# A change to a kernel

A Trainium2 kernel in raw Bass. Each change is traced through the code before it is run; then its result is given, and at the end why.

## The inputs

From the reference program:

~~~python
D_MODEL = 1024
BATCH = 1
SEQ = 256
DEPTH = 2
FOX_HEADS = 8
FOX_HEAD_DIM = 64
FOX_WIDTH = FOX_HEADS * FOX_HEAD_DIM
MLA_HEADS = 8
MLA_NOPE_DIM = 64
MLA_ROPE_DIM = 32
MLA_V_DIM = 64
MLA_WIDTH = MLA_HEADS * MLA_V_DIM
D_MIX = FOX_WIDTH + MLA_WIDTH
Q_LORA_RANK = 256
KV_LORA_RANK = 128
ROPE_THETA = 10000.0
IN_WIDTH = 3 * FOX_WIDTH + FOX_HEADS + Q_LORA_RANK + KV_LORA_RANK + MLA_ROPE_DIM
Q_BLOCK = 128
N_GROUPS = 8
EXPERTS_PER_GROUP = 4
N_EXPERTS = N_GROUPS * EXPERTS_PER_GROUP
TOP_K_IN_GROUP = 2
D_EXPERT = 256
EXPERT_BLOCK = 128
NORM_EPS = 1e-6
MIX_WIDTH = D_MODEL // 2
RET_HEAD_DIM = 128
RET_HEADS = MIX_WIDTH // RET_HEAD_DIM
RET_CHUNK = 128
ROPE_BASE = 10000.0
RWKV_HEAD_DIM = 64
RWKV_HEADS = MIX_WIDTH // RWKV_HEAD_DIM
DECAY_LORA = 64
AAA_LORA = 64
GATE_LORA = 128
CONV_WIDTH = 3
N_BRANCHES = 3
RET_COLS = 4 * MIX_WIDTH
RWKV_COLS = 3 * MIX_WIDTH + DECAY_LORA + AAA_LORA + GATE_LORA
CONV_COLS = 3 * MIX_WIDTH
N_GROUPS_2 = 4
TOP_K = 2
def setup_inputs(seed=0):
    out = dict(first_inputs(seed))
    for name, value in second_inputs(seed + 1).items():
        if name != "x":
            out[name + "_2"] = value
    return out
def setup_inputs(seed=0):
    import zlib
    import numpy as np
    out = dict(_drawn_inputs(seed))
    spreads = {}
    factors = {'q_norm': 2.889,
     'norm1_g_2': 3.206,
     'norm2_g_2': 3.994,
     'final_norm_g_2': 8.601,
     'b_ada_2': 2.672,
     'b_gate_2': 8.0,
     'ret_gn_g_2': 8.0,
     'rwkv_k_k_2': 17.804,
     'rwkv_gn_g_2': 29.979,
     'b_router_group_2': 22.755,
     'b_router_expert_2': 7.081}
    for name, (base, spread) in spreads.items():
        noise = np.random.default_rng([zlib.crc32(name.encode()), seed]).standard_normal(out[name].shape)
        drawn = base * np.exp(spread * noise) if base else spread * noise
        out[name] = __import__('jax').numpy.asarray(drawn.astype(out[name].dtype))
    for name, factor in factors.items():
        out[name] = (out[name] * factor).astype(out[name].dtype)
    return out
~~~

## The kernel

This version passes the check below. Parts that the changes do not touch are left out, as marked.

~~~python
from contextlib import ExitStack
import numpy as np
import concourse.bass as bass
from concourse import mybir
F32 = mybir.dt.float32
I32 = mybir.dt.int32
ALU = mybir.AluOpType
ACT = mybir.ActivationFunctionType
AX = mybir.AxisListType.X
P = 128
L = 2
T = 256
TT = T // P
D = 1024
KT = D // P
# ... lines 16 to 31 left out
RING = 6
SLOT = 4096
# ... lines 34 to 52 left out
        freq = np.float32(10000.0) ** (-np.arange(half, dtype=np.float32) / np.float32(half))
        put(f"freq{half}", np.tile(freq.astype(np.float32)[None, :], (P, 1)))
    lg = np.log1p(-np.exp2(-5.0 - np.arange(RH, dtype=np.float32))).astype(np.float32)
    rel = (p[None, :] - p[:, None]).astype(np.float32)
    scale = np.float32(P ** -0.5)
    put("ret_in", np.stack([np.where(rel >= 0, np.exp(lg[h] * np.maximum(rel, 0)), 0) * scale for h in range(RH)], 1))
    put("ret_k", np.exp(lg[None, :] * (P - 1 - p[:, None])) * scale)
    put("ret_q", np.exp(lg[None, :] * (p[:, None] + 1.0)))
    same = p[:, None] // CH == p[None, :] // CH
    put("before", same & (p[:, None] < p[None, :]))
    put("upto", same & (p[:, None] <= p[None, :]))
    put("after", same & (p[:, None] > p[None, :]))
    put("chunk", p[:, None] // CH == np.arange(NCH)[None, :])
    put("iota", np.tile(np.arange(1.0, 33.0)[None, :], (P, 1)))
    put("start", np.tile((np.arange(T) % CH == 0)[None, :], (P, 1)))
    put("inner", np.tile((np.arange(T) % CH != 0)[None, :], (P, 1)))
    return np.ascontiguousarray(np.concatenate(cols, 1))
CONST_TABLE = constants()
VEC1, VEC2, VECG = {}, {}, {}
VEC1_PARTS = [("attn_norm", 8), ("q_norm", 2), ("kv_norm", 1), ("fox_out_norm", 4), ("mla_out_norm", 4), ("ffn_norm", 8)]
VEC2_PARTS = [("norm1_g_2", 8), ("norm2_g_2", 8), ("b_ada_2", 48), ("ret_gn_g_2", 4), ("rwkv_mu_2", 14), ("rwkv_w0_2", 4),
              ("rwkv_a0_2", 4), ("rwkv_k_k_2", 4), ("rwkv_k_a_2", 4), ("rwkv_r_k_2", 4), ("rwkv_gn_g_2", 4),
              ("conv_w_2", 12), ("b_gate_2", 24)]
VECG_PARTS = [("final_norm", 8), ("final_norm_g_2", 8)]
for _table, _parts in ((VEC1, VEC1_PARTS), (VEC2, VEC2_PARTS), (VECG, VECG_PARTS)):
    _at = 0
    for _name, _n in _parts:
        _table[_name] = (_at, _at + _n)
        _at += _n
N1 = sum(n for _, n in VEC1_PARTS)
N2 = sum(n for _, n in VEC2_PARTS)
NV = sum(n for _, n in VECG_PARTS)
R1_N, R2_N = NG1 + NE, NG2 + NE
# ... lines 86 to 92 stand in the diff
    with ctx:
        def sb(name, shape, dt=F32):
            return ctx.enter_context(nc.sbuf_tensor(name, shape, dt))
        owners, layer_sems = [ctx], []
        def sem(name):
            s = owners[-1].enter_context(nc.semaphore(name))
            layer_sems.append(s)
            return s
        def step(eng, s):
            count = [0]
            def run(ins):
                count[0] += 1
                ins.then_inc(s, 1)
                eng.wait_ge(s, count[0])
            return run
        ring = sb("ring", [P, RING, SLOT])
        hT = sb("hT", [P, KT, T])
        xnT = sb("xnT", [P, KT, T])
        cst = sb("cst", [P, CONST_TABLE.shape[1]])
        vec = sb("vec", [P, max(N1, N2)])
        vecg = sb("vecg", [P, NV])
        row = sb("row", [1, 64])
        small = sb("small", [P, SMALL1])
        rope_tab = sb("rope_tab", [P, 2, TT, ROPE // 2])
        ret_tab = sb("ret_tab", [P, 2, TT, P // 2])
        arena = sb("arena", [P, 17920])
        mod = sb("mod", [P, 6 * KT])
        mod_sums = sb("mod_sums", [P, L, 6 * KT])
        gains = sb("gains", [P, 2, KT])
        offs = sb("offs", [P, 112], I32)
        meta = sb("meta", [P, 2], I32)
        spare = sb("spare", [P, 2])
        pc = sb("pc", [P, MT, TT * NCH])
        bank = [ctx.enter_context(nc.psum_tensor(f"bank{i}", [P, 512], F32)) for i in range(8)]
# ... lines 127 to 138 left out
        def ar(at, *shape, n=P):
            size = int(np.prod(shape))
            v = arena[0:n, at:at + size]
            if len(shape) == 2:
                v = v.rearrange("p (a b) -> p a b", a=shape[0])
            if len(shape) == 3:
                v = v.rearrange("p (a b c) -> p a b c", a=shape[0], b=shape[1])
            return v
        sets = [dict(loaded=[sem(f"w_loaded{i}_{s}") for s in range(RING)], used=sem(f"w_used{i}"), vec_in=sem(f"vec_in{i}")) for i in range(2)]
        turn = [0]
        def w_loaded(s):
            return sets[turn[0]]["loaded"][s]
        def w_used():
            return sets[turn[0]]["used"]
        def load(sp, n, src, width=SLOT):
            if n >= RING:
                sp.wait_ge(w_used(), n - RING + 1)
            sp.dma_start(ring[:, n % RING, 0:width], src).then_inc(w_loaded(n % RING), 16)
        def load_early(sp, n, src, width=SLOT):
            sp.dma_start(ring[:, n, 0:width], src).then_inc(sets[1 - turn[0]]["loaded"][n], 16)
        def arrived(pe, n):
            pe.wait_ge(w_loaded(n % RING), 16 * (n // RING + 1))
        def chunk(n, kt, width):
            return ring[:, n % RING, 0:kt * width].rearrange("p (k w) -> p k w", k=kt)
        def vectors_early(sp, model, l, i):
            vec_in = sets[i]["vec_in"]
            if model == 1:
                parts = ((vec[:, 0:N1], "vec1"), (row[:, 0:HEADS], "row1"), (small[:], "small1"))
            else:
                parts = ((vec[:, 0:N2], "vec2"), (row[:, 0:R2_N], "row2"), (small[:, 0:SMALL2], "small2"))
            for dest, name in parts:
                sp.dma_start(dest, dram[name][l]).then_inc(vec_in, 16)
        def first_chunks(model, l):
            if model == 1:
                return [(dram["w_in1"][l, n], SLOT) for n in range(3)] + [(dram["w_rest1"][l], KT * REST)] + [(dram["w_o1"][l, n], SLOT) for n in range(2)]
            return [(dram["w_conv2"][l, n], SLOT) for n in range(3)] + [(dram["w_in2"][l, n + 4], SLOT) for n in range(3)]
# ... lines 175 to 193 stand in the diff
            s_dve = sem("setup_dve")
            angles = sem("angles_ready")
            pos_i = arena[:, 0:2 * TT].bitcast(I32)
            pos_f = ar(8, 2 * TT)
            turns = ar(16, 2, TT, 80)
            turns_i = arena[:, 400:400 + 320].bitcast(I32)
            ang = ar(800, 2, TT, 80)
            ang2 = ar(1200, 2, TT, 80)
            neg = ar(1600, 2, TT, 80)
            half = (ROPE // 2, P // 2)
            with nc.Block() as block:
                @block.sync
                def _(sp):
                    sp.dma_start(cst[:], dram["consts"]).then_inc(in_loaded, 16)
                    sp.dma_start(hT[:], dram["x"]).then_inc(x_loaded, 16)
                    sp.dma_start(vecg[:], dram["vecg"]).then_inc(in_loaded, 16)
                    sp.dma_start(pos_i[:, 0:TT], dram["positions"]).then_inc(in_loaded, 16)
                    sp.dma_start(pos_i[:, TT:2 * TT], dram["positions_2"]).then_inc(in_loaded, 16)
                    sp.dma_start(c_all, dram["c_row"]).then_inc(c_loaded, 16)
                    vectors_early(sp, 1, 0, 0)
                    for n, (src, width) in enumerate(first_chunks(1, 0)[0:4]):
                        load(sp, n, src, width)
                @block.vector
                def _(dve):
                    then = step(dve, s_dve)
                    dve.wait_ge(in_loaded, 64)
                    then(nc.vector.tensor_copy(pos_f, pos_i))
                    for a in (ang, ang2):
                        then(nc.vector.memset(a, 0.0))
                    for w in range(2):
                        for t in range(TT):
                            then(nc.vector.tensor_scalar(ang[:, w, t, 0:half[w]], K(f"freq{half[w]}"),
# ... lines 226 to 249 left out
                def _(act):
                    act.wait_ge(c_loaded, 16)
                    nc.scalar.activation(c_all, c_all, ACT.Silu)
# ... lines 253 to 259 left out
        def norm_sems(tag):
            return tuple(sem(f"{tag}_{n}") for n in ("added", "sq", "sum", "root"))
        def norm_squares(act, sems, b, known=False):
            added, sq_ready, sum_ready, root_ready = sems
# ... lines 264 to 269 left out
            nc.scalar.activation(rstd, b[:, 0:T], ACT.Sqrt, scale=1.0 / D, bias=EPS).then_inc(root_ready, 1)
        def norm_sums(pe, sems, b, ks=range(KT)):
            added, sq_ready, sum_ready, root_ready = sems
# ... lines 273 to 276 left out
                    last.then_inc(sum_ready, 1)
        def norm_rstd(dve, sems):
            added, sq_ready, sum_ready, root_ready = sems
            dve.wait_ge(root_ready, 1)
            nc.vector.reciprocal(rstd, rstd)
        def norm_scale(dve, scaled, gain, dest):
            for k in range(KT):
                last = nc.vector.scalar_tensor_tensor(dest[:, k, :], hT[:, k, :], gain[:, k:k + 1], rstd, ALU.mult, ALU.mult)
                if scaled is not None:
                    last.then_inc(scaled, 1)
        def norm_shift(act, scaled, shifted, shift):
            for k in range(KT):
                act.wait_ge(scaled, k + 1)
                nc.scalar.activation(xnT[:, k, :], xnT[:, k, :], ACT.Identity, bias=shift[:, k:k + 1]).then_inc(shifted, 1)
        fqT, fkT = ar(0, 4, T), ar(1024, 4, T)
        fv = ar(2048, TT, MW)
        rest = ar(3072, TT, REST)
        latn = ar(3920, TT, QR + KVR)
        cqT, ckvT = ar(4688, 2, T), ar(5200, T)
        qS = ar(5456, TT, HEADS * QKD).rearrange("p t (h d) -> p t h d", d=QKD)
        kS = ar(6992, TT, HEADS * QKD).rearrange("p t (h d) -> p t h d", d=QKD)
        vS = ar(8528, TT, MW)
        qmT, kmT = ar(9552, HEADS, T, n=QKD), ar(11600, HEADS, T, n=QKD)
        mixT = ar(13648, KT, T)
        lf = ar(15696, TT, HEADS)
        uq = small[:, 0:2 * UQ_N].rearrange("p (k n) -> p k n", k=2)
        ukv = small[:, 2 * UQ_N:2 * UQ_N + UKV_N]
        wr1 = small[:, 2 * UQ_N + UKV_N:SMALL1].rearrange("p (k n) -> p k n", k=KT)
        def moe1_chunk(l, n):
            return dram["w_exp1"][l, n - MOE1]
        def project1(l, ada):
            scaled = sem("n1a_scaled")
            places = (4096, 8192)
# ... lines 310 to 317 stand in the diff
                    for n in range(MOE1, MOE1 + 4):
                        load(sp, n, moe1_chunk(l, n))
                @block.tensor
                def _(pe):
                    for n in range(2):
                        arrived(pe, n)
                        w = chunk(n, KT, MW)
                        for j in range(4):
                            for k in range(KT):
                                if n == 0 and j == 0:
                                    pe.wait_ge(scaled, k + 1)
                                last = nc.tensor.matmul(bank[2 * n + j // 2][:, T * (j % 2):T * (j % 2) + T], w[:, k, P * j:P * j + P],
                                                        xnT[:, k, :], start=k == 0, stop=k == KT - 1)
                        last.then_inc(w_used(), 1)
                    for n, width in ((2, MW), (3, REST)):
                        arrived(pe, n)
                        w = chunk(n, KT, width)
                        for t in range(TT):
                            o = bank[2 * n + t]
                            for k in range(KT):
                                last = nc.tensor.matmul(o[:, 0:width], xnT[:, k, P * t:P * t + P], w[:, k, :],
                                                        start=k == 0, stop=k == KT - 1)
                                if k == 0 and n == 3:
                                    nc.tensor.matmul(o[:, 0:HEADS], K("ones", 1), row[0:1, 0:HEADS], start=False, stop=False)
                        last.then_inc(w_used(), 1)
                dests = [fqT[:, 0:2], fqT[:, 2:4], fkT[:, 0:2], fkT[:, 2:4], fv[:, 0], fv[:, 1], rest[:, 0], rest[:, 1]]
                @block.scalar
                def _(act):
                    for b in (0, 2, 4, 6):
                        act.wait_ge(w_used(), b // 2 + 1)
                        nc.scalar.copy(dests[b], bank[b][:, 0:REST if b == 6 else 512])
                @block.vector
                def _(dve):
                    dve.wait_ge(sets[turn[0]]["vec_in"], 48)
# ... lines 352 to 359 stand in the diff
            for o, a, b in ((tmp[0], x1, cos), (tmp[1], x2, sin), (tmp[2], x2, cos)):
                nc.vector.tensor_tensor(o, a, b, ALU.mult)
            then(nc.vector.tensor_tensor(tmp[3], x1, sin, ALU.mult))
            nc.vector.tensor_tensor(x1, tmp[0], tmp[1], ALU.subtract)
            then(nc.vector.tensor_tensor(x2, tmp[2], tmp[3], ALU.add))
        def latents():
            sq_ready, ms_ready, root_ready, lat_ready, turned, lat_T, q_ready, kv_ready, kv_ready2, q_in_sbuf, forget_e, forget_l = (
                sem(f"lat_{n}") for n in ("sq", "ms", "root", "lat", "turned", "T", "q", "kv", "kv2", "qsb", "fe", "fl"))
            s_dve = sem("lat_dve")
            junk = ar(9552, QR)
            ss = ar(15712, 4)
            e = ar(15720, TT, HEADS)
            kr = rest[:, :, REST - ROPE:REST]
            kr1, kr2 = kr[:, :, 0:ROPE // 2], kr[:, :, ROPE // 2:ROPE]
            tmp = [ar(9900 + 256 * i, TT, HEADS * ROPE // 2).rearrange("p t (h d) -> p t h d", h=HEADS) for i in range(4)]
            tmpk = [ar(9900 + 32 * i, TT, ROPE // 2) for i in range(4)]
            fl = rest[:, :, 0:HEADS]
            with nc.Block() as block:
                @block.scalar
                def _(act):
                    for i in range(4):
                        t, lo, n = i % 2, (HEADS, HEADS + QR)[i // 2], (QR, KVR)[i // 2]
                        nc.scalar.activation(junk[:, 0:n], rest[:, t, lo:lo + n], ACT.Square, accum_out=ss[:, i:i + 1]).then_inc(sq_ready, 1)
                        act.wait_ge(sq_ready, i + 1)
                    act.wait_ge(ms_ready, 1)
                    nc.scalar.activation(ss, ss, ACT.Sqrt).then_inc(root_ready, 1)
                    act.wait_ge(forget_e, 1)
                    nc.scalar.activation(e, e, ACT.Exp, scale=-1.0).then_inc(forget_l, 1)
                    act.wait_ge(forget_l, 1)
                    nc.scalar.activation(e, e, ACT.Ln, bias=1.0).then_inc(forget_l, 1)
                    for t in range(TT):
                        act.wait_ge(q_ready, t + 1)
                        for g in range(2):
# ... lines 393 to 443 left out
        def turn_qk():
            turned = sem("qk_turned")
# ... lines 446 to 464 left out
        def attention():
            NH = 2 * HEADS
            COLS = P + T
            z_free, decay_ready, scores_ready, z_ready, top_ready, e_ready, r_ready, p_ready, p_turned, pT_ready, out_ready, out_taken = (
                sem(f"att_{n}") for n in ("zfree", "decay", "scores", "z", "top", "e", "r", "p", "turned", "pT", "out", "taken"))
            s_dve = sem("att_dve")
# ... lines 471 to 485 left out
            with nc.Block() as block:
# ... lines 487 to 555 left out
                        if i < NH:
                            softmax(i)
                        if 1 <= i <= NH:
                            finish(i - 1)
                        if i + 2 < HEADS:
                            decays(i + 2)
                        if i >= 4 and i % 2 == 0:
                            take((i - 4) // 2)
                @block.scalar
                def _(act):
                    def exps(h):
                        act.wait_ge(top_ready, h + 1)
                        for t, (a, b) in enumerate(parts):
                            nc.scalar.activation(zb[h % 3][:, a:b], zb[h % 3][:, a:b], ACT.Exp, bias=top[h % 2][:, t:t + 1],
                                                 accum_out=tot[h % 2][:, t:t + 1]).then_inc(e_ready, 1)
                    def to_sbuf(h):
                        act.wait_ge(p_turned, h + 1)
                        if h >= 2:
                            act.wait_ge(out_ready, h - 1)
                        nc.scalar.copy(pT[h % 2], bank[2 + h % 2][:, 0:COLS]).then_inc(pT_ready, 1)
                    for i in range(NH + 1):
                        if i < NH:
                            exps(i)
                        if i >= 1:
                            to_sbuf(i - 1)
        def head_rms_out(l, ada):
            sq_ready, sums_ready, log_ready, rstd_ready, mix_ready, proj_ready = (
                sem(f"mix_{n}") for n in ("sq", "sums", "log", "rstd", "ready", "proj"))
            norms = norm_sems("n1b")
            heads = ar(4096, KT, T)
            places = (0, 6144)
            out_bank = lambda j: bank[(4, 5, 6, 7, 1, 2, 3, 4)[j]]
            gain = vec[:, VEC1["fox_out_norm"][0]:VEC1["mla_out_norm"][1]]
# ... lines 589 to 596 stand in the diff
                def _(act):
                    nc.scalar.preload_act_table_set("natural_log_exp_and_others")
                    for b in range(4):
                        act.wait_ge(sums_ready, b + 1)
                        nc.scalar.activation(heads[:, 2 * b:2 * b + 2, :], bank[b][:, :].rearrange("p (a t) -> p a t", a=2), ACT.Ln, scale=1.0 / HD, bias=EPS).then_inc(log_ready, 1)
                        act.wait_ge(log_ready, b + 1)
                        nc.scalar.activation(heads[:, 2 * b:2 * b + 2, :], heads[:, 2 * b:2 * b + 2, :], ACT.Exp, scale=-0.5).then_inc(rstd_ready, 1)
                    norm_squares(act, norms, bank[0])
                @block.tensor
                def _(pe):
                    for b in range(4):
                        pe.wait_ge(sq_ready, b + 1)
                        nc.tensor.matmul(bank[b][:, :], K("blk64"), heads[:, 2 * b:2 * b + 2, :], start=True, stop=True).then_inc(sums_ready, 1)
                    for n in range(4, 6):
                        arrived(pe, n)
                        w = chunk(n, KT, MW)
                        for j in range(4):
                            if n == 5 and j == 3:
                                pe.wait_ge(norms[0], 1)
                            for k in range(KT):
                                if n == 4 and j == 0:
                                    pe.wait_ge(mix_ready, k + 1)
                                last = nc.tensor.matmul(out_bank(4 * (n - 4) + j)[:, 0:T], w[:, k, P * j:P * j + P], mixT[:, k, :],
                                                        start=k == 0, stop=k == KT - 1)
                            last.then_inc(w_used() if j == 3 else proj_ready, 1)
                            if n == 5 and j >= 2:
                                norm_sums(pe, norms, bank[0], range(4 * (j - 2), 4 * (j - 2) + 4))
                @block.vector
                def _(dve):
                    for b in range(4):
                        nc.vector.tensor_tensor(heads[:, 2 * b:2 * b + 2, :], mixT[:, 2 * b:2 * b + 2, :], mixT[:, 2 * b:2 * b + 2, :], ALU.mult).then_inc(sq_ready, 1)
                    for j in range(KT):
                        dve.wait_ge(rstd_ready, j // 2 + 1)
                        nc.vector.scalar_tensor_tensor(mixT[:, j, :], mixT[:, j, :], gain[:, j:j + 1], heads[:, j, :], ALU.mult,
                                                       ALU.mult).then_inc(mix_ready, 1)
# ... lines 632 to 639 stand in the diff
                                dve.wait_ge(w_used(), n + 1)
                            nc.vector.tensor_tensor(hT[:, j, :], hT[:, j, :], out_bank(j)[:, 0:T], ALU.add).then_inc(norms[0], 1)
                    norm_rstd(dve, norms)
        qt, kt_, vt = (ar(1024 * i, TT, MW) for i in range(3))
        sgT = ar(3072, MT, T)
        mixed = ar(4096, 14, T)
        rT, kT, vT = (ar(4096 + 1024 * i, MT, T) for i in range(3))
        lowT = ar(7168, 2, T)
        convT = [ar(7680 + 1024 * i, MT, T) for i in range(3)]
        y_ret, y_rwkv, y_conv = (ar(10752 + 1024 * i, MT, T) for i in range(3))
        lora_wa, lora_g = small[:, 0:MW], small[:, MW:2 * MW]
        wr2 = small[:, 2 * MW:2 * MW + KT * R2_N].rearrange("p (k n) -> p k n", k=KT)
        def load2(sp, l, n):
            if n < RWKV:
                load(sp, n, dram["w_conv2"][l, n - CONV])
            elif n < LORA:
                load(sp, n, dram["w_in2"][l, n - RWKV + 4])
            elif n == LORA:
                load(sp, n, dram["w_low2"][l], KT * 2 * P)
            elif n < MERGE:
                load(sp, n, dram["w_in2"][l, n - RET])
            elif n < OUT2:
                load(sp, n, dram["w_merge2"][l, n - MERGE])
            elif n < MOE2:
                load(sp, n, dram["w_o2"][l, n - OUT2])
            else:
                load(sp, n, dram["w_exp2"][l, n - MOE2])
        qd, kd = ar(15872, RH, P), ar(16384, RH, P)
        def halves(x):
            v = x.rearrange("p t (h d) -> p t h d", h=RH)
            return v[:, :, :, 0:64], v[:, :, :, 64:P]
        def project2(l):
            s_dve = sem("p2_dve")
            before = ar(13824, 14, T)
            mu, cw = V2("rwkv_mu_2"), V2("conv_w_2")
            taken = [sem("p2_act_taken"), sem("p2_dve_taken")]
            scaled, shifted = sem("n2a_scaled"), sem("n2a_shifted")
# ... lines 677 to 687 left out
            with nc.Block() as block:
                @block.sync
                def _(sp):
                    for n in range(RING, MERGE + RING):
# ... lines 692 to 724 left out
                def _(dve):
# ... lines 726 to 757 left out
                    then(nc.vector.tensor_tensor(mod[:], mod_sums[:, l, :], V2("b_ada_2"), ALU.add))
# ... lines 759 to 772 left out
        def retention(l):
            turned, qk_ready, s_ready, st_ready, o_ready, o_taken = (sem(f"ret_{n}") for n in ("turned", "qk", "s", "st", "o", "taken"))
# ... lines 775 to 818 left out
        def head_norm(tag, y, sq, sums, n, eps, gain, finish):
            mean_ready, flat, sq_ready, var_ready, log_ready, rstd_ready = (sem(f"{tag}_{x}") for x in ("mean", "flat", "sq", "var", "log", "rstd"))
            s_dve = sem(f"{tag}_dve")
# ... lines 822 to 860 left out
        def rwkv_inputs():
            low_ready, lora_ready, s_ready, a_ready, kk_ready, sq_ready, ss_ready, ms_ready, log_ready, kn_ready, cum_ready, ex_in, rk_ready, rk_sum = (
                sem(f"wkv_{n}") for n in ("low", "lora", "s", "a", "kk", "sq", "ss", "ms", "log", "kn", "cum", "exin", "rk", "rksum"))
            s_dve = sem("wkv_dve")
# ... lines 865 to 870 left out
            with nc.Block() as block:
                @block.scalar
                def _(act):
                    nc.scalar.preload_act_table(ACT.Sigmoid)
                    nc.scalar.activation(lowT[0:64, 0, :], lowT[0:64, 0, :], ACT.Tanh).then_inc(low_ready, 1)
                    nc.scalar.activation(lowT[:, 1, :], lowT[:, 1, :], ACT.Sigmoid).then_inc(low_ready, 1)
                    act.wait_ge(kk_ready, 1)
                    nc.scalar.activation(sq, khT, ACT.Square).then_inc(sq_ready, 1)
                    for j in range(MT):
                        act.wait_ge(lora_ready, 1)
                        nc.scalar.activation(wT[:, j, :], bank[j // 2][:, T * (j % 2):T * (j % 2) + T], ACT.Sigmoid, bias=V2("rwkv_w0_2")[:, j:j + 1]).then_inc(s_ready, 1)
                    for j in range(MT):
                        act.wait_ge(lora_ready, 2)
                        nc.scalar.activation(aT[:, j, :], bank[2 + j // 2][:, T * (j % 2):T * (j % 2) + T], ACT.Sigmoid, bias=V2("rwkv_a0_2")[:, j:j + 1]).then_inc(a_ready, 1)
# ... lines 885 to 949 left out
        def rwkv_turn():
            turned = sem("wkvt_turned")
# ... lines 952 to 974 left out
        def rwkv_solve():
            mats, masked, akv_ready, x_ready, sq_done, pow_ready, x_prod, fin_ready, fin_taken, y_set = (
                sem(f"sol_{n}") for n in ("mats", "masked", "akv", "x", "sqr", "pow", "xprod", "fin", "taken", "yset"))
            s_dve = sem("sol_dve")
# ... lines 979 to 1079 left out
        def rwkv_chain():
            gh_ready, gh_taken, next_ready, state_ready, y_ready, y_taken = (
                sem(f"chn_{n}") for n in ("gh", "taken", "next", "state", "y", "ytaken"))
            s_dve = sem("chn_dve")
# ... lines 1084 to 1120 left out
                    pe.wait_ge(y_taken, NCH)
                    products(1, 1)
                    chain(1)
                @block.vector
                def _(dve):
                    then = step(dve, s_dve)
                    nc.vector.memset(S[0], 0.0).then_inc(state_ready, 1)
                    blocks = K("blk64").unsqueeze(1).broadcast_to([P, 2, P])
                    for t in range(TT):
                        if t:
                            dve.wait_ge(state_ready, NCH * t + 1)
                        for f in range(2):
                            dve.wait_ge(gh_ready, 2 * t + f + 1)
                            for c in range(NCH):
                                o = bank[4 * f + c][:, :].rearrange("p (q k s) -> p q k s", q=2, k=2)
                                nc.vector.tensor_tensor(G[f][:, :, c, :], o[:, :, 0, :], blocks, ALU.mult)
                                last = nc.vector.tensor_tensor(H[f][:, :, c, :], o[:, :, 1, :], blocks, ALU.mult)
                            then(last)
                            nc.vector.tensor_tensor(H[f], H[f], pc[:, 2 * f:2 * f + 2, NCH * t:NCH * t + NCH].unsqueeze(3).broadcast_to([P, 2, NCH, P]), ALU.mult)
                            flat = G[f].rearrange("p q c s -> p (q c) s")
                            nc.vector.tensor_tensor(flat, flat, K("ident").unsqueeze(1).broadcast_to([P, 2 * NCH, P]), ALU.add).then_inc(gh_taken, 1)
                        dve.wait_ge(gh_taken, 2 * t + 2)
                        for c in range(NCH):
                            n = NCH * t + c
                            dve.wait_ge(next_ready, n + 1)
                            for q in range(4):
                                last = nc.vector.scalar_tensor_tensor(S[(n + 1) % 2][:, q, :], s_bank[:, P * q:P * q + P], pc[:, q, n:n + 1], H[q // 2][:, q % 2, c, :], ALU.mult, ALU.add)
                            last.then_inc(state_ready, 1)
                            dve.wait_ge(y_ready, n + 1)
                            ys = y_rwkv[:, :, P * t + CH * c:P * t + CH * c + CH]
                            nc.vector.tensor_tensor(ys, ys, y_bank[:, 0:4 * CH].rearrange("p (q s) -> p q s", q=4), ALU.add).then_inc(y_taken, 1)
        merged = ar(14848, KT, T)
# ... lines 1153 to 1165 stand in the diff
                        n = MERGE + 3 * i
                        for d in range(KT):
                            m = KT * i + d
                            if d % 4 == 0:
                                arrived(pe, n + d // 4)
                            if m >= 8:
                                pe.wait_ge(taken, m - 7)
                            w = chunk(n + d // 4, KT, MW)
                            for k in range(KT):
                                last = nc.tensor.matmul(bank[m % 8][:, 0:T], w[:, k, P * (d % 4):P * (d % 4) + P], xnT[:, k, :], start=k == 0, stop=k == KT - 1)
                            if d % 4 == 3:
                                last.then_inc(w_used(), 1)
                            if d == 0:
                                arrived(pe, n + 2)
                            w = chunk(n + 2, MT, D)
                            for k in range(MT):
                                last = nc.tensor.matmul(bank[m % 8][:, T:2 * T], w[:, k, P * d:P * d + P], ys[i][:, k, :], start=k == 0, stop=k == MT - 1)
# ... lines 1183 to 1188 stand in the diff
                            if d < KT - 1:
                                act.wait_ge(pair_ready, (KT - 1) * i + d + 1)
                            else:
                                act.wait_ge(w_used(), MERGE + 3 * i + 3)
                            if m >= 4:
                                act.wait_ge(taken, m - 3)
                            nc.scalar.activation(sg[:, m % 4, :], bank[m % 8][:, 0:T], ACT.Sigmoid, bias=V2("b_gate_2")[:, m:m + 1]).then_inc(gate_ready, 1)
# ... lines 1196 to 1203 stand in the diff
                        else:
                            nc.vector.tensor_tensor(tmp[:, m % 2, :], sg[:, m % 4, :], bank[m % 8][:, T:2 * T], ALU.mult).then_inc(taken, 1)
                            dve.wait_ge(taken, m + 1)
                            then(nc.vector.tensor_tensor(merged[:, d, :], merged[:, d, :], tmp[:, m % 2, :], ALU.add))
        def project_out2(l):
            proj_ready = sem("o2_proj")
            out_bank = lambda d: bank[(0, 1, 2, 3, 5, 6, 7, 0)[d]]
            norms = norm_sems("n2b")
            with nc.Block() as block:
                @block.sync
                def _(sp):
                    for n in range(MOE2 + 4, MOE2 + RING):
                        load2(sp, l, n)
                @block.tensor
                def _(pe):
                    for n in range(OUT2, OUT2 + 2):
                        arrived(pe, n)
                        w = chunk(n, KT, MW)
                        for j in range(4):
                            if n > OUT2 and j == 3:
                                pe.wait_ge(norms[0], 1)
                            for k in range(KT):
                                last = nc.tensor.matmul(out_bank(4 * (n - OUT2) + j)[:, 0:T], w[:, k, P * j:P * j + P], merged[:, k, :],
                                                        start=k == 0, stop=k == KT - 1)
                            last.then_inc(w_used() if j == 3 else proj_ready, 1)
                        norm_sums(pe, norms, bank[4], range(2) if n == OUT2 else range(2, KT))
                @block.scalar
                def _(act):
                    norm_squares(act, norms, bank[4])
                @block.vector
                def _(dve):
                    for d in range(KT):
                        if d % 4 < 3:
                            dve.wait_ge(proj_ready, d // 4 * 3 + d % 4 + 1)
                        else:
                            dve.wait_ge(w_used(), OUT2 + d // 4 + 1)
# ... lines 1240 to 1253 left out
        xtok = ar(0, TT, D)
# ... lines 1255 to 1257 left out
        Yw = ar(4608, D)
# ... lines 1259 to 1263 left out
        def moe(tag, feed, n0, f, wr, ng, bias_row, gain, shift, gate_col, after):
# ... lines 1265 to 1270 left out
            logits_ready, gs_ready, ge_ready, zs_ready, ze_ready, tok_turned, tok_taken, sel_ready, rank_ready, tables_ready = (
                sem(f"{tag}_{n}") for n in ("logits", "gs", "ge", "zs", "ze", "turned", "ttaken", "sel", "rank", "tables"))
            s_dve = sem(f"{tag}_dve")
            scaled, lgT_ready, lg_turned = (sem(f"{tag}_{n}") for n in ("scaled", "lgT", "lgturned"))
            shifted = sem(f"{tag}_shifted") if shift is not None else scaled
            norms = norm_sems("nx")
            onehot_ready, low_gathered, high_gathered, low_taken, high_taken, silu_ready, hid_made, hid_turned, hidT_ready, gw_ready, gw_turned, gwT_ready, y1_done, y1_taken, y0_taken, sum_ready = (
                sem(f"{tag}_{n}") for n in ("onehot", "xlow", "xhigh", "xlowtaken", "xhightaken", "silu", "hid", "hidturned", "hidT", "gw", "gwturned", "gwT", "y1", "y1taken", "y0taken", "sum"))
# ... lines 1279 to 1295 left out
            def slot(n):
                return (n0 + n) % RING
# ... lines 1298 to 1303 left out
            with nc.Block() as block:
                @block.sync
                def _(sp):
                    def fetch(q, n):
                        sp.dma_start(ring[:, slot(n), :], feed(q, n)).then_inc(w_loaded(slot(n)), 16)
                    for n in range(RING, per_turn):
                        sp.wait_ge(w_used(), n0 + n - RING + 1)
# ... lines 1311 to 1314 left out
                    if per_turn == RING:
                        for q in range(1, NQ):
                            last_item = sp.value_load(offs[0:1, LAST_AT + q - 1:LAST_AT + q], min_val=0, max_val=ITEMS * per_turn)
                            for n in range(RING):
# ... lines 1319 to 1321 left out
                    else:
                        n_items = items(sp)
                        with sp.Fori(1, n_items) as it:
                            q = sp.value_load(offs[0:1, bass.ds(QUAD_AT + it, 1)], min_val=0, max_val=NQ - 1)
                            for n in range(per_turn):
                                sp.wait_ge(w_used(), it * per_turn + (n0 + n - RING + 1))
                                fetch(q, n)
                        past_end = n_items * per_turn
                    if after:
                        ahead = first_chunks(*after)
                        for n in range(RING):
                            sp.wait_ge(w_used(), past_end + (n0 + n - RING + 1))
                            load_early(sp, slot(n), *ahead[slot(n)])
                @block.tensor
                def _(pe):
# ... lines 1337 to 1383 left out
                    def item(it, more, first_item=False):
                        if first_item:
                            loads = 0
                        elif per_turn == RING:
                            loads = pe.value_load(offs[0:1, bass.ds(LOADS_AT + it, 1)], min_val=0, max_val=16 * NQ)
                        else:
                            loads = it * (16 * per_turn // RING)
                        def here(n):
                            pe.wait_ge(w_loaded(slot(n)), loads + 16 * ((n0 + n) // RING + 1))
# ... lines 1393 to 1423 left out
                        for j in range(ft):
                            n = n_gu + j
                            here(n)
                            for half, o in ((1, y1_bank), (0, y0_bank)):
                                for e in range(QUAD):
                                    at = D * e + MW * half
# ... lines 1430 to 1444 left out
                def _(act):
# ... lines 1446 to 1469 left out
                    def item(it, more):
# ... lines 1471 to 1478 left out
                        nc.scalar.copy(Yw[:, MW:D], y1_bank[:, :]).then_inc(y1_taken, 1)
# ... lines 1480 to 1618 left out
        def store():
            scaled, stored = sem("nf2_scaled"), sem("out_stored")
# ... lines 1621 to 1631 left out
        for l in range(L):
            with ExitStack() as stack:
                owners.append(stack)
                layer_sems.clear()
                ada = ada_sems()
                project1(l, ada)
# ... lines 1638 to 1640 left out
                head_rms_out(l, ada)
                moe("e1", lambda q, n: dram["w_exp1"][l, 6 * q + n], MOE1, F1, wr1, NG1, None, V1("ffn_norm"), None, None, (1, 1) if l + 1 < L else (2, 0))
# ... lines 1643 to 1645 left out
        for l in range(L):
            with ExitStack() as stack:
# ... lines 1648 to 1659 left out
                moe("e2", lambda q, n: dram["w_exp2"][l, q * 12 + n], MOE2, F2, wr2, NG2, row[0:1, 0:R2_N], gains[:, 1, :], mod[:, 24:32], mod[:, 40:48], (2, l + 1) if l + 1 < L else None)
# ... lines 1661 to 1674 left out
def by_rows(w):
    l, ne, k, n = w.shape
    kk = SLOT // (4 * n)
    w = w.reshape(l, ne // 4, 4, k // (kk * P), kk, P, n)
    return np.moveaxis(w, (2, 3, 4, 5), (5, 2, 4, 3)).reshape(l, ne // 4, k // (kk * P), P, SLOT)
def packed(parts, inputs, layered=True):
    return np.concatenate([columns(inputs[n].reshape(L, -1) if layered else inputs[n].reshape(-1)) for n, _ in parts], -1)
def layouts(i):
# ... lines 1683 to 1689 left out
    a["row1"] = i["b_f"].reshape(L, 1, HEADS)
# ... lines 1691 to 1694 left out
    a["w_exp1"] = np.concatenate([by_rows(np.concatenate([i["w_gate"], i["w_up"]], -1)), by_rows(i["w_down"])], 2).reshape(L, -1, P, SLOT)
    w2 = i["w_in_2"]
    a["vec2"] = packed(VEC2_PARTS, i)
    a["row2"] = np.concatenate([i["b_router_group_2"], i["b_router_expert_2"]], -1).reshape(L, 1, R2_N)
    ada = i["w_ada_2"].reshape(L, D, -1, 4, P)
    a["w_ada2"] = np.moveaxis(ada, 1, -1).swapaxes(2, 3).reshape(L, -1, P, SLOT)
    a["c_row"] = np.broadcast_to(i["c_2"].reshape(1, D), (P, D))
# ... lines 1702 to 1704 left out
    gates = in_chunks(i["w_gate_2"]).reshape(L, 3, 2, P, SLOT)
    a["w_merge2"] = np.concatenate([gates, tiled(i["w_branch_2"])[:, :, None]], 2).reshape(L, 9, P, SLOT)
# ... lines 1707 to 1709 left out
    a["w_exp2"] = np.concatenate([by_rows(i[f"w_exp_{n}_2"]) for n in ("gate", "up", "down")], 2).reshape(L, -1, P, SLOT)
    return {k: np.ascontiguousarray(v) for k, v in a.items()}
def kernel(**inputs):
# ... lines 1713 to 1716 left out
    dram = {n: nc.dram_tensor(f"in_{n}", a.shape, mybir.dt.from_np(a.dtype), kind="ExternalInput").ap() for n, a in arrays.items()}
    out = nc.dram_tensor("out", (P, KT, T), F32, kind="ExternalOutput").ap()
    build(nc, dram, out)
    r = run_bass_kernel_spmd(nc, [{f"in_{n}": a for n, a in arrays.items()}], core_ids=[0])
    y = np.asarray(r.results[0]["out"])
    return np.ascontiguousarray(np.moveaxis(y, 0, 1).reshape(D, T).T).reshape(1, T, D)
~~~

## The check

Each version is built for the chip and then run in the instruction-level simulator with its race detector on. The run must end, and the outputs must be finite and agree with the reference within bounds. A version can fail by a data race, a semaphore race, a deadlock, NaN or inf, wrong values, a read of memory that it has not written, or a refusal by the build. The simulator fills memory that was never written with NaN and refuses most reads of bytes that still belong to an earlier tile.

## Change 1, to the kernel above

~~~diff
--- before.py
+++ after.py
@@ -86,7 +86,7 @@
 SMALL1 = 2 * UQ_N + UKV_N + KT * R1_N
 SMALL2 = 2 * MW + KT * R2_N
 CONV, RWKV, LORA, RET, MERGE, OUT2, MOE2 = 0, 3, 6, 7, 11, 20, 22
-ADA1, ADA2 = 8, 4
+ADA_CHUNKS, ADA_P1, ADA_HEADS = 12, 4, 2
 MOE1 = 6
 def build(nc, dram, out):
     ctx = ExitStack()
@@ -175,19 +175,21 @@
         c_all = ar(15744, D)
         def ada_sems():
             return [sem(f"ada_in{i}") for i in range(2)], sem("ada_used")
-        def ada_load(sp, sems, l, i, places):
+        def ada_load(sp, sems, l, ch, i, places):
             ada_in, ada_used = sems
             if i >= 2:
                 sp.wait_ge(ada_used, i - 1)
-            sp.dma_start(ar(places[i % 2], SLOT), dram["w_ada2"][l, i]).then_inc(ada_in[i % 2], 16)
-        def ada_dots(dve, sems, l, i, places):
+            sp.dma_start(ar(places[i % 2], SLOT), dram["w_ada2"][l, ch]).then_inc(ada_in[i % 2], 16)
+        def ada_dots(dve, sems, l, ch, i, places, c, js=range(4)):
             ada_in, ada_used = sems
-            dve.wait_ge(ada_in[i % 2], 16 * (i // 2 + 1))
-            for j in range(4):
+            if js[0] == 0:
+                dve.wait_ge(ada_in[i % 2], 16 * (i // 2 + 1))
+            for j in js:
                 w = ar(places[i % 2] + D * j, D)
-                last = nc.vector.scalar_tensor_tensor(w, w, 1.0, c_all, ALU.mult, ALU.mult,
-                                                      accum_out=mod_sums[:, l, 4 * i + j:4 * i + j + 1])
-            last.then_inc(ada_used, 1)
+                last = nc.vector.scalar_tensor_tensor(w, w, 1.0, c, ALU.mult, ALU.mult,
+                                                      accum_out=mod_sums[:, l, 4 * ch + j:4 * ch + j + 1])
+            if j == 3:
+                last.then_inc(ada_used, 1)
         def setup():
             in_loaded, x_loaded, c_loaded = sem("in_loaded"), sem("x_loaded"), sem("c_loaded")
             sums = norm_sems("n1a0")
@@ -310,8 +312,8 @@
             with nc.Block() as block:
                 @block.sync
                 def _(sp):
-                    for i in range(ADA1):
-                        ada_load(sp, ada, l, i, places)
+                    for i in range(ADA_P1):
+                        ada_load(sp, ada, 0, ADA_P1 * l + i, i, places)
                     if l == 0:
                         for n in range(4, 6):
                             load(sp, n, *first_chunks(1, 0)[n])
@@ -352,8 +354,8 @@
                     norm_scale(dve, scaled, V1("attn_norm"), xnT)
                     for b in (1, 3, 5, 7):
                         if b < 7:
-                            for i in ((0, 1, 2), (3, 4, 5), (6, 7))[b // 2]:
-                                ada_dots(dve, ada, l, i, places)
+                            for i in ((0, 1), (2,), (3,))[b // 2]:
+                                ada_dots(dve, ada, 0, ADA_P1 * l + i, i, places, c_all)
                         dve.wait_ge(w_used(), b // 2 + 1)
                         nc.vector.tensor_copy(dests[b], bank[b][:, 0:REST if b == 7 else 512])
         def rotate(then, x1, x2, cos, sin, tmp):
@@ -589,8 +591,8 @@
             with nc.Block() as block:
                 @block.sync
                 def _(sp):
-                    for i in range(ADA1, ADA1 + ADA2):
-                        ada_load(sp, ada, l, i, places)
+                    for i in range(ADA_HEADS):
+                        ada_load(sp, ada, 0, L * ADA_P1 + ADA_HEADS * l + i, ADA_P1 + i, places)
                     for n in range(MOE1 + 4, MOE1 + 6):
                         load(sp, n, moe1_chunk(l, n))
                 @block.scalar
@@ -632,8 +634,9 @@
                     for n in range(4, 6):
                         for i in range(4):
                             j = 4 * (n - 4) + i
-                            if j in (0, 1, 3, 5):
-                                ada_dots(dve, ada, l, ADA1 + (0, 1, 3, 5).index(j), places)
+                            if j in (1, 3):
+                                i = j // 2
+                                ada_dots(dve, ada, 0, L * ADA_P1 + ADA_HEADS * l + i, ADA_P1 + i, places, c_all)
                             if i < 3:
                                 dve.wait_ge(proj_ready, 3 * (n - 4) + i + 1)
                             else:
@@ -1153,13 +1156,24 @@
         def merge(l):
             pair_ready, gate_ready, taken, s_dve = sem("mrg_pair"), sem("mrg_gate"), sem("mrg_taken"), sem("mrg_dve")
             ys = (y_ret, y_rwkv, y_conv)
+            ada, c_in, c_ready = ada_sems(), sem("mrg_c"), sem("mrg_cready")
+            ahead = l + 1 < L
+            places, c_raw, c_now = (512, 4608), ar(8704, D), ar(9728, D)
             sg = ar(13824, 4, T)
             tmp = ar(0, 2, T)
             with nc.Block() as block:
                 @block.sync
                 def _(sp):
+                    if ahead:
+                        sp.dma_start(c_raw, dram["c_row"]).then_inc(c_in, 16)
                     for n in range(MERGE + RING, OUT2 + RING):
+                        if ahead:
+                            i = n - MERGE - RING
+                            ada_load(sp, ada, l + 1, i, i, places)
                         load2(sp, l, n)
+                    if ahead:
+                        for i in range(OUT2 - MERGE, ADA_CHUNKS):
+                            ada_load(sp, ada, l + 1, i, i, places)
                 @block.tensor
                 def _(pe):
                     for i in range(3):
@@ -1183,6 +1197,9 @@
                             last.then_inc(w_used() if d == KT - 1 else pair_ready, 1)
                 @block.scalar
                 def _(act):
+                    if ahead:
+                        act.wait_ge(c_in, 16)
+                        nc.scalar.activation(c_now, c_raw, ACT.Sigmoid).then_inc(c_ready, 1)
                     for i in range(3):
                         for d in range(KT):
                             m = KT * i + d
@@ -1196,8 +1213,14 @@
                 @block.vector
                 def _(dve):
                     then = step(dve, s_dve)
+                    if ahead:
+                        dve.wait_ge(c_ready, 1)
+                        then(nc.vector.tensor_tensor(c_now, c_now, c_raw, ALU.mult))
                     for m in range(3 * KT):
                         d = m % KT
+                        if ahead and 2 <= m:
+                            i = m // 2
+                            ada_dots(dve, ada, l + 1, i, i, places, c_now, range(2 * (m % 2), 2 * (m % 2) + 2))
                         dve.wait_ge(gate_ready, m + 1)
                         if m < KT:
                             nc.vector.tensor_tensor(merged[:, d, :], sg[:, m % 4, :], bank[m % 8][:, T:2 * T], ALU.mult).then_inc(taken, 1)
~~~

### Trace

1. Hunks in order.
 - Constants: `ADA1, ADA2` become `ADA_CHUNKS, ADA_P1, ADA_HEADS = 12, 4, 2`.
 - `ada_load`: a separate `ch` selects the DRAM chunk; `i` selects place, semaphore and wait.
 - `ada_dots`: adds `ch`, `c` and `js`; waits only if `js[0] == 0` and increments `ada_used` only if `j == 3`.
 - `project1` sync and vector: four chunks per layer, all for `mod_sums[:, 0]`.
 - `head_rms_out` sync: two chunks, at `i` = 4 and 5.
 - `head_rms_out` vector: dots at `j in (1, 3)`, with a new assignment `i = j // 2`.
 - `merge`: new semaphores, arena places 512 and 4608, `c_raw` at 8704, `c_now` at 9728, twelve loads for layer `l + 1`, a Sigmoid on scalar, a multiply and split dots on vector.

2. Do the chunks cover `mod_sums[:, 0]`? `project1` takes `ADA_P1 * l + i`: 0..3 for l=0 and 4..7 for l=1. `head_rms_out` takes `8 + 2 * l + i`: 8, 9 and then 10, 11. All 12 chunks, columns 0..47, are written before the second model. This closes.

3. Do the `project1` counts hold? Loads 0 and 1 do not wait. Load 2 waits `ada_used` >= 1 and load 3 waits >= 2. Vector performs (0, 1) at b=1, (2) at b=3 and (3) at b=5. Load 2 goes to place 4096 after dots 0, load 3 to 8192 after dots 1. The waits on `ada_in[i % 2]` are 16, 16, 32, 32. No cycle: loads precede the weight loads on sync, and the dots they need depend only on earlier loads. `js` is `range(4)`, so j ends at 3 and each call increments once. This closes.

4. `head_rms_out` loads: i=4 waits `ada_used` >= 3 and i=5 waits >= 4, both already met. They write ar(0, 4096) and ar(6144, 4096), which miss `heads` (4096..6144), `mixT` (13648..15696) and `c_all` (15744..16768). Dots 4 waits `ada_in[0]` >= 48, the sum of loads 0, 2, 4; dots 5 waits `ada_in[1]` >= 48. This closes.

5. Does the new `i = j // 2` change anything later in the iteration? The enclosing loop is `for i in range(4)`, with `j = 4 * (n - 4) + i`. After the dots the same name is read: `if i < 3:` and `dve.wait_ge(proj_ready, 3 * (n - 4) + i + 1)`, else `dve.wait_ge(w_used(), n + 1)`. Trips for n=4:
 - j=0: i=0, wait `proj_ready` >= 1.
 - j=1: i starts at 1 and is rebound to 0; the wait is `proj_ready` >= 1, not 2.
 - j=2: i=2, wait `proj_ready` >= 3.
 - j=3: i starts at 3 and is rebound to 1; `i < 3` is true, so the wait is `proj_ready` >= 2 instead of `w_used()` >= 5.
 For n=5, j is 4..7, none is in (1, 3), and the waits are 4, 5, 6 and `w_used` >= 6.

6. What does the tensor engine promise at those values? `last.then_inc(w_used() if j == 3 else proj_ready, 1)` gives `proj_ready` 1 after output 0, 2 after output 1, 3 after output 2; output 3 signals only `w_used`. `out_bank(1)` is bank 5 and `out_bank(3)` is bank 7. Vector then executes `tensor_tensor(hT[:, j, :], hT[:, j, :], out_bank(j)[:, 0:T], ALU.add)`. At j=1 it may read bank 5 while the eight matmuls for output 1 are writing it. At j=3 it may read bank 7 with `proj_ready` 3 (carried from j=2) while output 3 is still being accumulated.

7. Could another wait order those reads? Before j=1 vector has waited on `rstd_ready`, `proj_ready` >= 1 and `ada_in[0]`. Scalar's `rstd_ready` follows `sums_ready`, from before the projection. The DMA semaphore comes from loads issued without any wait on output 1. Before j=3 it adds `ada_in[1]` and `proj_ready` 3, none after output 3. The time the dots take gives delay, not order. The Trainium skill's PSUM page states that a tensor write against a vector access on one bank and quadrant needs a semaphore, or collides and returns wrong data. The missing order exists on every run, first at l=0 of the first model.

8. `merge` space: places cover 512..8704, `c_raw` 8704..9728, `c_now` 9728..10752, and `y_ret` begins at 10752. `tmp` is 0..512, `sg` 13824..14848, `merged` from 14848. Sigmoid times `c_raw` gives Silu; `c_ready` and `step` order its writes and reads. `ada_dots` operands are SBUF fp32, legal on vector. No overlap here.

9. `merge` deadlock? For i up to 9, load i follows `load2(16 + i)`, which waits `w_used` >= 11 + i. For i=1 that is 12, met by the tensor engine at m=3 with no `taken` wait. For i=4, needed at m=8, it is 15, met at m=11, needing `taken` 4. For i=8, needed at m=16, it is 19, met at m=23, needing `taken` 16, which vector has given after m=15. Loads 9 to 11 wait `ada_used` 8, 9, 10, given by dots 8, 9, 10. No cycle.

10. Does `merge` do every chunk? The guard is `if ahead and 2 <= m` with `i = m // 2`, so m=2..23 gives i=1..11. Chunk 0 is loaded but has no dots. `mod_sums[:, 1, 0:4]` has no printed writer, and `project2(1)` reads `mod_sums[:, l, :]`. Any initialising line would be among those left out. Also load 2 reuses place 512 after `ada_used` >= 1, now from dots 1.

11. Ranking. The PSUM reads in `head_rms_out` come first, in the first layer of the first model, with no ordering edge on any schedule. The unwritten sums are reached only in `project2(1)`, later. A report of a data race on bank 5, between the projection matmuls and vector's residual add, is forecast.

Verdict before the run: it fails with a data race (chance of passing: 2 in 100).

### Result

The version failed with a data race.

~~~text
PsumBankConflict: PSUM bank conflict (core 0): DVE READ(bank5) and the earlier PE WRITE(bank5) both use PSUM bank 5, partitions 0-31, and nothing orders them: the earlier instruction is PE instruction #312 and engine DVE is only synchronized with PE instructions through #304.
Prior Instruction I-1139 :  PE Matmult out=[dt.float32@bank5_set:[[512, 128], [1, 256]]] in=[dt.float32@arena_set+15440:[[17920, 128], [1, 256]], dt.float32@ring_set+20096:[[24576, 128], [1, 128]]] start_tensor_calc=False stop_tensor_calc=True tile_size=(128, 128) tile_position=(0, 0)  update:S[mix_proj]++1
Current Instruction I-1236 : DVE TensorTensor wait:S[mix_proj]>=1 out=[dt.float32@hT_set+256:[[2048, 128], [1, 256]]] in=[dt.float32@hT_set+256:[[2048, 128], [1, 256]], dt.float32@bank5_set:[[512, 128], [1, 256]]] op=AluOpType.add  update:S[n1b_added]++1
~~~

## Trying a fix

Steps 5 and 6 found it: at j=1 the rebound `i` yields I-1236's `mix_proj` >= 1, and nothing orders it after I-1139, PE #312, which writes bank5. The repair needs a separate name. Step 10's missing chunk 0 in `merge` is mended by starting the dots at m=0.

~~~diff
--- before.py
+++ after.py
@@ -636,6 +636,6 @@
                             j = 4 * (n - 4) + i
                             if j in (1, 3):
-                                i = j // 2
-                                ada_dots(dve, ada, 0, L * ADA_P1 + ADA_HEADS * l + i, ADA_P1 + i, places, c_all)
+                                a = j // 2
+                                ada_dots(dve, ada, 0, L * ADA_P1 + ADA_HEADS * l + a, ADA_P1 + a, places, c_all)
                             if i < 3:
                                 dve.wait_ge(proj_ready, 3 * (n - 4) + i + 1)
@@ -1219,5 +1219,5 @@
                     for m in range(3 * KT):
                         d = m % KT
-                        if ahead and 2 <= m:
+                        if ahead:
                             i = m // 2
                             ada_dots(dve, ada, l + 1, i, i, places, c_now, range(2 * (m % 2), 2 * (m % 2) + 2))
~~~

Vector now waits `proj_ready` 2 at j=1 and `w_used` 5 at j=3. In `merge`, m=0..23 covers chunks 0 to 11; load 2 waits for dots 0, which waited for load 0. Load 8, needed at m=16, still has its `taken` 16 after m=15, so no cycle appears. What remains is the arena reuse at 512..10752, whose earlier users are partly in left-out lines, and the number of semaphores. Chance of passing: 88 in 100.

The patched version passed the check.

The run confirms that the version with both edits passes; it was not run on a chip. The rename cures the bank 5 fault and restores `w_used()` >= 5 at j=3, giving up no overlap and no part of the change. The `merge` edit mends a separate slip that no failing run had reached, and neither edit was run alone, so that the second was needed is argued from the code, not proven.

## Why change 1 failed

The rule that decides the case is that a vector read of a PSUM bank needs an order after the tensor writes to the same bank and quadrant. It comes from the message and from the Trainium skill's PSUM page. Before the change `.index(j)` computed the chunk inside the call and left the loop's `i` alone, so the waits were right. A chip is exposed too: a collision or an unfinished sum (not run).

The trace in hindsight. The forecast was right: the race on bank 5 came first. Steps 5 and 6 decided it, and both hold. The report supports step 7's claim that no other wait orders the bank 5 read.

The failing run stopped before bank 7 and step 10 could be tested. Step 10's second fault, chunk 0 of `merge` loaded without dots, follows from the printed lines. The patched version does not have it, because its guard is plain `if ahead:`. Whether `mod_sums` is initialised rests on left-out lines, as the step says.

To carry over. When a change adds an assignment inside a Python loop that emits instructions, check whether later code reads that name, the loop variable above all, and recompute every later semaphore threshold, bank and address that depends on it.
